# A change to a kernel

A Trainium2 kernel in raw Bass. Each change is traced through the code before it is run; then its result is given, and at the end why.

## The inputs

From the reference program:

~~~python
D_MODEL = 1024
BATCH = 1
SEQ = 256
DEPTH = 2
GRID_W = 64
HEAD_DIM = 64
A_Q_HEADS = 8
A_KV_HEADS = 2
A_GROUP = A_Q_HEADS // A_KV_HEADS
B_HEADS = 4
B_V_DIM = 2 * HEAD_DIM
A_WIDTH = A_Q_HEADS * HEAD_DIM
B_WIDTH = B_HEADS * B_V_DIM
A_Q_COLS = A_Q_HEADS * HEAD_DIM
A_KV_COLS = A_KV_HEADS * HEAD_DIM
B_QK_COLS = 2 * B_HEADS * HEAD_DIM
B_V_COLS = B_HEADS * B_V_DIM
IN_COLS = A_Q_COLS + 2 * A_KV_COLS + 2 * B_QK_COLS + B_V_COLS
N_BRANCH = 2
D_FF = 2816
Q_BLOCK = 128
ROPE_THETA = 10000.0
ROPE_AXIS_DIM = HEAD_DIM // 2
N_ADA = 9
EPS = 1e-6
CTX_LEN = 256
MIX_HALF = D_MODEL // 2
RET_HEADS = 4
RET_DV = MIX_HALF // RET_HEADS
RET_DK = RET_DV // 2
RET_DECAY_BASE = 5
GLA_HEADS = 4
GLA_DV = MIX_HALF // GLA_HEADS
GLA_DK = GLA_DV // 2
GLA_GATE_RANK = 16
GLA_GATE_TAU = 16.0
SCAN_CHUNK = 64
RET_QK = RET_HEADS * RET_DK
RET_V = RET_HEADS * RET_DV
GLA_QK = GLA_HEADS * GLA_DK
GLA_V = GLA_HEADS * GLA_DV
ATT_HEAD_DIM = 64
ATT_Q_HEADS = D_MODEL // ATT_HEAD_DIM
def setup_inputs(seed=0):
    out = dict(first_inputs(seed))
    for name, value in second_inputs(seed + 1).items():
        if name != "x":
            out[name + "_2"] = value
    return out
def setup_inputs(seed=0):
    import zlib
    import numpy as np
    out = dict(_drawn_inputs(seed))
    spreads = {}
    factors = {'ada_b': 4.479,
     'norm_g': 7.278,
     'qk_g': 8.0,
     'lam_p': 8.0,
     'subln_g': 8.0,
     'b_gate': 24.742,
     'final_g': 2.777,
     'ev_gla_gk_b_2': 8.0,
     'ev_gla_norm_g_2': 91.068,
     'od_sink_2': 34.157,
     'ev_ret_theta_2': 6.468}
    for name, (base, spread) in spreads.items():
        noise = np.random.default_rng([zlib.crc32(name.encode()), seed]).standard_normal(out[name].shape)
        drawn = base * np.exp(spread * noise) if base else spread * noise
        out[name] = __import__('jax').numpy.asarray(drawn.astype(out[name].dtype))
    for name, factor in factors.items():
        out[name] = (out[name] * factor).astype(out[name].dtype)
    return out
~~~

## The kernel

This version passes the check below. Parts that the changes do not touch are left out, as marked.

~~~python
from contextlib import ExitStack
import numpy as np
import concourse.bass as bass
from concourse import mybir
F32 = mybir.dt.float32
F32R = mybir.dt.float32r
ALU = mybir.AluOpType
ACT = mybir.ActivationFunctionType
AX_X = mybir.AxisListType.X
P = 128
T = 256
D = 1024
KB = D // P
# ... lines 14 to 18 left out
BODIES = 5
# ... lines 20 to 22 left out
LN_EXP = "natural_log_exp_and_others"
EXP_TANH = "exp_and_others"
def shape_constants():
# ... lines 26 to 28 left out
    ones = np.ones((P, P))
# ... lines 30 to 46 left out
    base = np.concatenate([ident, ones, blk, rot, sel_even, sel_odd, tri_f, tri_b, tri_s, pos_f, pos_b, cols], 1)
# ... lines 48 to 67 left out
BASE_W = _at
# ... lines 69 to 71 left out
        self.sem, self.name, self.book, self.count = sem, name, book, 0
    def next(self, key):
        self.count += 1
        self.book[self.name, key] = self.count
        return 1
# ... lines 77 to 80 left out
    def at(self, key):
        if self.book["known"]:
            return self.book[self.name, key]
        return 1
def program(nc, A, out_ap, book):
    ctx = ExitStack()
    with ctx:
# ... lines 88 to 96 left out
        xhi = sb("xhi", [P, KB, T], F32R)
# ... lines 98 to 101 left out
        resx = sb("resx", [P, KB, T])
        resc = sb("resc", [P, KB, T])
        nraw = sb("nraw", [P, KB, T])
        modw = sb("modw", [P, 2, CH])
        base = sb("base", [P, BASE_W])
        table = sb("table", [P, TABLE_W])
        pcol = sb("pcol", [P, 512])
        cact = sb("cact", [P, 3, KB])
        mcol = sb("mcol", [P, 38 * KB])
        ecol = sb("ecol", [P, 160])
        arena = sb("arena", [P, 47 * 256])
        R = ctx.enter_context(nc.psum_tensor("R", [P, 4, 512], F32))
        Y = ctx.enter_context(nc.psum_tensor("Y", [P, 4, 512], F32))
# ... lines 115 to 117 left out
        ident, ones = K("ident"), K("ones")
        eps6, eps5, one = K("cols")[:, 0:1], K("cols")[:, 1:2], K("cols")[:, 2:3]
# ... lines 120 to 122 left out
        def part(at, blocks, width=T):
            return arena[:, at * 256:at * 256 + blocks * width].rearrange("p (b t) -> p b t", b=blocks)
# ... lines 125 to 170 left out
        def ec(name, k=0, n=None):
            a, w = ecol_at[name]
            return ecol[:, a + k:a + k + (w - k if n is None else n)]
        stat = ecol[:, 80:160]
# ... lines 175 to 178 left out
        MODS = {
# ... lines 180 to 189 left out
        mod_first, mod_col, m = {}, {}, 0
        for phase in MODS:
# ... lines 192 to 196 left out
        def mc(key, k=0, n=1):
# ... lines 198 to 206 left out
        first, n = {}, 0
# ... lines 208 to 221 left out
        mod_taken = sem("mod_taken")
        act_done, gated_done = sem("act_done"), sem("gated_done")
        hidhi_done, hidden_ready = sem("hidhi_done"), sem("hidden_ready")
        param_landed = sem("param_landed")
        table_landed = signal("table_landed")
        x_landed = sem("x_landed")
        lrw_landed = signal("lrw_landed")
        out_landed = sem("out_landed")
        pe_out = signal("pe_out")
        act_out = signal("act_out")
        dve_out = signal("dve_out")
        x_split = signal("x_split")
# ... lines 234 to 238 left out
        words = lambda ap: ap.rearrange("p b t -> p (b t)")
# ... lines 240 to 268 left out
        MLP_LN = {"Mc": ("lx0", resx), "M0": ("lc1", resc)}
        EVEN_LN = {"c": ("n6", resx), "x": ("lc0", resc)}
        block = ctx.enter_context(nc.Block())
        @block.sync
        def _(sp):
# ... lines 274 to 288 stand in the diff
                dst = stage[:, n % RING, :].rearrange("p (a b) -> p a b", a=shape[0])
                sp.dma_start(dst, src).then_inc(chunk_landed[n % RING], 16)
# ... lines 291 to 295 left out
            def table_load(which, after):
                sp.wait_ge(*after)
                a = BASE_W + which * TABLE_W
                sp.dma_start(table[:], A["const"][:, a:a + TABLE_W]).then_inc(table_landed.sem, table_landed.dma(which))
# ... lines 300 to 332 left out
            def even_small(which):
                sp.wait_ge(dve_out.sem, dve_out.at(("even_free", which)))
                e = EVEN
                key = lrw_landed
                sp.dma_start(e["lrw"], A["ev_w_in_2"][0].rearrange("(k p) n -> p k n", p=P)[:, :, 3072:3104]).then_inc(key.sem, key.dma((which, 0)))
                sp.dma_start(e["gkw"], A["ev_gla_gk_w_2"][0].rearrange("a r n -> r a n")).then_inc(key.sem, key.dma((which, 1)))
                sp.dma_start(e["gkb"], A["ev_gla_gk_b_2"].rearrange("a b n -> a (b n)")).then_inc(key.sem, key.dma((which, 2)))
# ... lines 340 to 361 left out
            sp.wait_ge(act_out.sem, act_out.at("out"))
            sp.dma_start(out_ap.rearrange("b (a p) d -> p (b a) d", p=P),
                         nraw[:].rearrange("p b t -> p (b t)").rearrange("p (a d) -> p a d", a=2)).then_inc(out_landed, 16)
            sp.wait_ge(out_landed, 16)
        @block.gpsimd
        def _(pool):
            def mod_load(m, w, l, v, i=0):
                for q in range(4):
# ... lines 370 to 372 left out
                    src = w[l].rearrange("(k p) n -> p k n", p=P)[:, 2 * q:2 * q + 2, bass.ds(v * 1024, 1024)]
                    pool.dma_start(modw[:, c % 2, :].rearrange("p (a b) -> p a b", a=2), src).then_inc(mod_landed[c % 2], 16)
# ... lines 375 to 383 left out
        def _(pe):
            mm = nc.tensor.matmul
# ... lines 386 to 397 left out
            def split_wait(key, q=3):
                pe.wait_ge(x_split.sem, x_split.at((key, q)))
# ... lines 400 to 415 left out
            def down_chunk(n, slot, i, opens, ends=None):
                pe.wait_ge(lo_done, START + n + 1 + 6 * i)
                for d in range(8):
                    for f in range(2):
                        last = product(Y[:, d // 2, (d % 2) * T:(d % 2) * T + T], f * 1024 + d * P, f, d,
                                       (hhi[:, slot, f, :], hlo[:, slot, f, :]), n % RING,
# ... lines 422 to 427 stand in the diff
                def up_gate(j, n, i=0):
                    if j == 0:
# ... lines 430 to 433 left out
                def up(j, n, i=0):
                    pe.wait_ge(gated_done, START + pr + j + 2 * i)
                    up_chunk(n, R[:, 1, :], i)
# ... lines 437 to 440 left out
                up(0, n + 1)
                zero_y()
                m = mod_first[name] + len(MODS[name][0]) - 1
# ... lines 444 to 454 stand in the diff
                    mm(Y[:, b, :], zero.to_broadcast([P, P]), zero.to_broadcast([P, 512]), start=True, stop=False,
                       skip_group_check=True)
            def mlp(name):
                n, pr = first[name], pair0[name]
                def up(j, n, i=0):
                    if j == 0:
                        first_chunk(n, R[:, 0, :], name)
                        return
                    pe.wait_ge(act_done, START + pr + j + 3 * i)
                    up_chunk(n, R[:, 0, :], i)
# ... lines 465 to 473 left out
                m = mod_first[name] + len(MODS[name][0]) - 1 if name in MODS else None
                with pe.Fori(0, BODIES) as b:
                    for j in range(3):
                        up(1 + j, n + 1 + 2 * j, b)
# ... lines 478 to 485 stand in the diff
                pe.wait_ge(mod_step, 8 * (m + 1) + 8 * i)
                if m > 0:
                    pe.wait_ge(mod_taken, m + i)
                for k in range(KB):
                    last = nc.tensor.transpose(banks[:, k // 4, (k % 4) * P:(k % 4 + 1) * P], macc_of(phase)[:, k * P:(k + 1) * P], ident)
                last.then_inc(mod_turned, 1)
            def column_sums(key):
                src, _, _, _, out = stats_of(key)
                if key == "n6":
                    pe.wait_ge(dve_out.sem, dve_out.at((key, "res", 3)))
                if key in ("lx0", "lc1"):
                    pe.wait_ge(dve_out.sem, dve_out.at((key, "centered", 3)))
                for h in range(4):
                    pe.wait_ge(act_out.sem, act_out.at((key, "sq", h)))
# ... lines 500 to 502 left out
            def mean_sums(key, src):
                if key in ("lc0", "lx1"):
                    pe.wait_ge(dve_out.sem, dve_out.at((key, "res", 3)))
                for k in range(8):
                    if k % 2 == 0:
                        pe.wait_ge(dve_out.sem, dve_out.at((key, "res", k // 2)))
                    last = mm(stats_of(key)[3], ones, src[:, k, :], start=k == 0, stop=k == 7, skip_group_check=True)
                last.then_inc(pe_out.sem, pe_out.next((key, "mean")))
            def rms_stat(key):
                column_sums(key)
# ... lines 513 to 518 left out
            pe.wait_ge(param_landed, nparam)
# ... lines 520 to 523 left out
            pe.wait_ge(x_landed, 32)
            for s, (src, res) in enumerate(((arena[:, 2048:4096], resx), (nraw[:].rearrange("p b t -> p (b t)"), resc))):
                v = src.rearrange("p (a d) -> p a d", a=2)
                for k in range(KB):
                    for a in range(2):
                        last = transpose(Y[:, k // 2, (k % 2) * T + a * P:(k % 2) * T + (a + 1) * P],
# ... lines 530 to 539 stand in the diff
                first_chunk(n, R[:, 0, :], ("in", l))
                for c in range(9):
# ... lines 542 to 547 left out
                pe.wait_ge(mod_taken, mod_first[f"in{l}"] + 2)
                for g, (a, w) in enumerate(((0, 2), (2, 2), (4, 1))):
                    pe.wait_ge(act_out.sem, act_out.at(("hsq", l, g)))
# ... lines 551 to 575 left out
                def scores(s):
                    hp, qt = s // 2, s % 2
                    if s >= 2:
                        pe.wait_ge(act_out.sem, act_out.at(("exp", l, s - 2)))
# ... lines 580 to 617 left out
                pe.wait_ge(act_out.sem, act_out.at(("kdup", l)))
                pe.wait_ge(act_out.sem, act_out.at(("vtok", l)))
                pe.wait_ge(dve_out.sem, dve_out.at(("roped", l, 1)))
                for s in range(8):
# ... lines 622 to 626 left out
                    up_chunk(n + s, R[:, 0, :])
                    if s >= 1:
# ... lines 629 to 638 stand in the diff
                    if c == 0:
                        split_wait(("branch_a", l), 1)
                    if c == 2:
                        split_wait(("branch_b", l), 1)
# ... lines 643 to 646 left out
                    for f in range(4):
                        bank = R[:, 2 * (c % 2) + f // 2, (f % 2) * T:(f % 2) * T + T]
                        for k in range(4):
# ... lines 650 to 655 stand in the diff
            def even(which):
                e = EVEN
                proj, vtok = e["proj"], e["vtok"]
                E = EVEN
# ... lines 660 to 666 left out
                for c in range(12):
# ... lines 668 to 684 left out
                    if c == 2:
                        pe.wait_ge(act_out.sem, act_out.at(("lr", which)))
# ... lines 687 to 693 left out
                if which == "x":
                    pe.wait_ge(mod_taken, mod_first["evx"] + 2)
                pe.wait_ge(drained.sem, drained.at(("ev", which, 11)))
                pe.wait_ge(act_out.sem, act_out.at(("la", which)))
# ... lines 698 to 704 left out
                pe.wait_ge(act_out.sem, act_out.at(("vt", which)))
                def head_out(u):
                    return Y[:, 2 + (u // 2) % 2, :]
                def decays(u):
                    kind, blk, d = u // 4, (u // 2) % 2, u % 2
                    if kind == 1:
                        pe.wait_ge(dve_out.sem, dve_out.at(("la", which)))
                        if u >= 5:
                            pe.wait_ge(act_out.sem, act_out.at(("ee", which, u - 1)))
# ... lines 714 to 773 left out
                def norm_sums(p):
                    pe.wait_ge(act_out.sem, act_out.at(("osq", which, p)))
                    mm(Y[:, p % 2, :], ones, E["sq"], start=True, stop=True) \
                        .then_inc(pe_out.sem, pe_out.next(("osum", which, p)))
# ... lines 778 to 792 left out
            def odd():
                O = ODD
# ... lines 795 to 806 left out
                for kt in range(4):
                    for f in range(2):
                        src = O["v"][:, f, kt * P:(kt + 1) * P]
                        last = transpose(Y[:, kt // 2, (kt % 2) * T + f * P:(kt % 2) * T + (f + 1) * P], src)
                last.then_inc(pe_out.sem, pe_out.next("odvt"))
                for g in range(5):
# ... lines 813 to 815 left out
                    src = [O["q"][:, 2 * g:2 * g + 2, :]] if g < 4 else [O["k"][:, 0, 0:T], O["k"][:, 1, 0:T]]
# ... lines 817 to 823 left out
                pe.wait_ge(act_out.sem, act_out.at("odvt"))
# ... lines 825 to 827 left out
                pe.wait_ge(act_out.sem, act_out.at("odkdup"))
                def scores(h):
                    r = 64 * (h % 2)
                    if h >= 2:
                        pe.wait_ge(act_out.sem, act_out.at(("odexp", h - 2)))
# ... lines 833 to 864 left out
                values(15)
                n = first["odo"]
# ... lines 867 to 875 stand in the diff
            rms_stat("n2")
            ffn("F1")
            rms_stat("n3")
            ffn("F2")
            rms_stat("n4")
# ... lines 881 to 897 left out
        def _(act):
# ... lines 899 to 904 left out
            def done(ins, key):
                ins.then_inc(act_out.sem, act_out.next(key))
            def conv(n, i=0):
                if isinstance(i, int) and n + 6 * i >= NCH:
                    return
                s = n % RING
                act.wait_ge(chunk_landed[s], 16 * (n // RING + 1) + 32 * i)
                if n >= RING:
                    act.wait_ge(chunk_used, n - RING + 1 + 6 * i)
                nc.scalar.copy(whi[:, s, :], stage[:, s, :]).then_inc(hi_done, 1)
# ... lines 915 to 921 left out
            def hidden_hi(name, j, slot, i=0, per=2):
# ... lines 923 to 927 left out
                nc.scalar.copy(hhi[:, slot, :, :], hid[:, slot, :, :]).then_inc(hidhi_done, 1)
# ... lines 929 to 965 left out
            def squares(key, src, ready):
                nc.scalar.preload_act_table_set(LN_EXP)
                for h in range(4):
                    if key == "n0":
                        act.wait_ge(act_out.sem, act_out.at(("turned", 1)))
                    else:
                        act.wait_ge(dve_out.sem, dve_out.at(ready(h)))
                    done(f(stats_of(key)[0][:, 2 * h:2 * h + 2, :], src[:, 2 * h:2 * h + 2, :], ACT.Square), (key, "sq", h))
# ... lines 974 to 990 stand in the diff
                        act.wait_ge(dve_out.sem, dve_out.at((key, "n", k // 2)))
                    last = f(xhi[:, k, :], nraw[:, k, :], ACT.Identity, bias=mc(("ada", l, 3 * i), k))
                    if k % 2 == 1:
                        done(last, (key, "xhi", k // 2))
# ... lines 995 to 1012 stand in the diff
                for c in range(9):
                    conv(n + c + 2)
                    act.wait_ge(chunk_used, n + c + 1)
                    nc.scalar.copy(words(proj[:, 2 * c:2 * c + 2, :]), R[:, c % 3, :]) \
# ... lines 1017 to 1074 left out
                    if s >= 1:
                        take_pt(s - 1)
# ... lines 1077 to 1095 stand in the diff
                E = EVEN
                n = first["ev" + which]
                proj = E["proj"]
# ... lines 1099 to 1125 left out
                def exps(u):
# ... lines 1127 to 1129 left out
                    if kind == 0:
                        src = K("pos_f" if d == 0 else "pos_b")
                        plus, minus = ec("lg", 2 * d + blk, 1), ec("neglg", 2 * d + blk, 1)
                    else:
                        act.wait_ge(pe_out.sem, pe_out.at(("bcum", which, u)))
                        src, plus, minus = R[:, 0, 0:T], 1.0 / 16.0, -1.0 / 16.0
                    f(E["eb"], src, ACT.Exp, scale=plus)
                    done(f(E["ei"], src, ACT.Exp, scale=minus), ("ee", which, u))
                def take_ke(u):
                    act.wait_ge(pe_out.sem, pe_out.at(("ke", which, u)))
                    nc.scalar.copy(words(E["kt"][u % 2]), R[:, 1, 0:T]).then_inc(drained.sem, drained.next(("ke", which, u)))
# ... lines 1141 to 1146 left out
                def norm_root(p):
                    act.wait_ge(pe_out.sem, pe_out.at(("osum", which, p)))
# ... lines 1149 to 1167 left out
            def odd():
                O = ODD
# ... lines 1170 to 1206 left out
                def take_o(b):
                    act.wait_ge(pe_out.sem, pe_out.at(("odpv", b)))
                    nc.scalar.copy(O["q"][:, b, :], Y[:, b % 2, 0:T]).then_inc(drained.sem, drained.next(("odo", b)))
# ... lines 1210 to 1254 left out
        def _(dve):
# ... lines 1256 to 1261 left out
            def done(ins, key):
                ins.then_inc(dve_out.sem, dve_out.next(key))
            def own(key):
                dve.wait_ge(dve_out.sem, dve_out.at(key))
            def conv(n, i=0):
                if isinstance(i, int) and n + 6 * i >= NCH:
                    return
                s = n % RING
                dve.wait_ge(hi_done, n + 1 + 6 * i)
                v.tensor_tensor(wlo[:, s, :], stage[:, s, :], whi[:, s, :].bitcast(F32), ALU.subtract).then_inc(lo_done, 1)
# ... lines 1272 to 1285 left out
            def mod_single(phase, q, lo, hi):
                for t in range(lo, hi):
                    mod_step_op(phase, mod_first[phase] + q, MODS[phase][0][q][3], t)
            def mod_loop(name, b, lo, hi):
                if name in MODS:
                    for t in range(lo, hi):
                        mod_step_op(name, mod_first[name] + len(MODS[name][0]), MODS[name][1][0][3], t, b)
            def take_mod(m, i=0, banks=None):
                banks = R[:, 2:4, :] if banks is None else banks
# ... lines 1295 to 1307 stand in the diff
                    last = v.tensor_tensor(cols, cols, pcol[:, row:row + 8 * (b - a)], ALU.add)
                    a = b
                link(last)
            def gated(name, j, bank, slot, i=0, per=2, used=0):
                dve.wait_ge(act_done, START + pair0[name] + j + 1 + per * i)
                if bank is not None:
                    dve.wait_ge(chunk_used, used + 1 + 6 * i)
                h = hid[:, slot, :, :].rearrange("p f t -> p (f t)")
                v.tensor_tensor(h, h, h if bank is None else bank, ALU.mult).then_inc(gated_done, 1)
# ... lines 1317 to 1320 left out
            def ffn(name):
# ... lines 1322 to 1328 left out
                mod_single(name, 0, 4, 8)
                with dve.Fori(0, BODIES) as b:
                    for j in range(2):
# ... lines 1332 to 1338 stand in the diff
                            take_mod(m, b)
# ... lines 1340 to 1350 stand in the diff
                conv(n + 2)
                gated(name, 0, None, 0, 0, 3)
# ... lines 1353 to 1355 left out
                if name in MODS:
# ... lines 1357 to 1361 left out
                def body(b):
                    for j in range(3):
# ... lines 1364 to 1372 left out
                        mod_loop(name, b, 3 * j, 3 * j + 2)
                if name == "M1":
                    with dve.Fori(0, BODIES - 1) as b:
                        body(b)
                    body(BODIES - 1)
                else:
# ... lines 1379 to 1386 stand in the diff
                    last = v.scalar_tensor_tensor(out=res[:, k, :], in0=Y[:, b, (k % 2) * T:(k % 2) * T + T],
                                                  scalar=gain(k), in1=res[:, k, :], op0=ALU.mult, op1=ALU.add)
                done(last, (key, "res", b))
            def ff_residual(name, key, res, gain, chunks):
                for b in range(4):
                    if b < 3:
                        dve.wait_ge(pe_out.sem, pe_out.at(("y", name, b)))
# ... lines 1394 to 1399 stand in the diff
                    dve.wait_ge(chunk_used, n + b + 1)
                    if b == 3 and next_split is not None:
                        split_lo(next_split)
                    residual_bank(key, res, gain, b)
            def wide(ap, blocks=KB):
                return ap.unsqueeze(1).to_broadcast([P, blocks, T])
            def affine(key, src, scale, shift, dst=None):
                dst = nraw if dst is None else dst
                for k in range(KB):
# ... lines 1409 to 1421 stand in the diff
                link(v.tensor_scalar(t, t, -0.5 / n, 1.5, ALU.mult, ALU.add))
                link(v.tensor_tensor(y, y, t, ALU.mult))
            def take_root(key, eps):
                dve.wait_ge(act_out.sem, act_out.at((key, "rstd")))
# ... lines 1426 to 1434 left out
            def rms(key, target, l, i):
# ... lines 1436 to 1443 left out
                def lo(q):
                    dve.wait_ge(act_out.sem, act_out.at((key, "xhi", q)))
# ... lines 1446 to 1448 left out
                    last.then_inc(x_split.sem, x_split.next((target, q)))
# ... lines 1450 to 1478 left out
            for i, count in enumerate((lo_done, gated_done, hidden_ready, act_done)):
                v.memset(stat[:, 72 + i:73 + i], 0.0).then_inc(count, START)
            done(v.memset(arena[:, (groups - 1) * P:groups * P], 0.0), "rows_clear0")
            dve.wait_ge(param_landed, 16 * (len(rows) + 4))
# ... lines 1483 to 1488 stand in the diff
            link(v.tensor_tensor(prod, lam[:, :, 0, :], lam[:, :, 1, :], ALU.mult))
            done(v.tensor_reduce(stat[0:1, 0:4], prod, AX_X, ALU.add), "lamdot")
            dve.wait_ge(pe_out.sem, pe_out.at("small"))
            v.tensor_copy(ec("sink"), R[:, 1, 0:16])
            done(v.tensor_copy(ec("theta"), R[:, 1, 16:24]), "small")
            dve.wait_ge(act_out.sem, act_out.at("lamexp"))
            e = stat[0:1, 0:4].rearrange("p (l a) -> p l a", a=2)
            link(v.tensor_tensor(stat[0:1, 4:6], e[:, :, 1], e[:, :, 0], ALU.subtract))
            for l in range(2):
                lam_init = 0.8 - 0.6 * float(np.exp(-0.3 * l))
                last = v.tensor_scalar(stat[0:1, 4 + l:5 + l], stat[0:1, 4 + l:5 + l], -lam_init, None, ALU.add)
# ... lines 1500 to 1518 stand in the diff
                ff_residual(name, key, resx, lambda k: ec("g2x", k, 1), 33)
            def mixer(l):
                n = first[f"in{l}"]
                proj = part(0, 18)
                m = mod_first[f"in{l}"]
# ... lines 1524 to 1532 left out
                for g, (a, w) in enumerate(((0, 2), (2, 2), (4, 1))):
                    dve.wait_ge(act_out.sem, act_out.at(("hrstd", l, g)))
# ... lines 1535 to 1556 left out
                def normalise(s):
                    pa, pd = prob(s)
                    o = 20 * (s % 2)
                    dve.wait_ge(act_out.sem, act_out.at(("exp", l, s)))
                    link(v.reciprocal(stat[:, o + 12:o + 16], stat[:, o + 8:o + 12]))
                    link(v.tensor_scalar(stat[:, o + 15:o + 16], stat[:, o + 15:o + 16], ec("neglam", l, 1), None, ALU.mult))
                    v.tensor_scalar(pd[:, 0, :], pd[:, 0, :], stat[:, o + 14:o + 15], None, ALU.mult).then_inc(dve_chain, 1)
# ... lines 1564 to 1567 left out
                    done(v.scalar_tensor_tensor(out=pd[:, 0, :], in0=pd[:, 1, :], scalar=stat[:, o + 15:o + 16], in1=pd[:, 0, :],
                                                op0=ALU.mult, op1=ALU.add), ("prob", l, s))
                n = first[f"gate{l}"]
                for s in range(8):
                    maxima(s)
# ... lines 1573 to 1589 stand in the diff
                        bank = R[:, 2 * (c % 2) + b, :].rearrange("p (f t) -> p f t", f=2)
                        if c < 2:
                            last = v.scalar_tensor_tensor(out=nraw[:, k:k + 2, :], in0=gates[:, k:k + 2, :], scalar=1.0, in1=bank,
# ... lines 1593 to 1595 left out
                        else:
                            link(v.scalar_tensor_tensor(out=tmp[:, 2 * b:2 * b + 2, :], in0=gates[:, 8 + k:10 + k, :], scalar=1.0,
# ... lines 1598 to 1604 stand in the diff
                    done(v.memset(stat[:, 76:77], 0.0), "table_free")
            def rope(key, rot_key, x, rot, tmp, w, cos, sin):
# ... lines 1607 to 1612 left out
            def even(which, res):
                E = EVEN
                proj = E["proj"]
# ... lines 1616 to 1618 left out
                for c in range(12):
# ... lines 1620 to 1634 left out
                    if c == 4:
                        dve.wait_ge(act_out.sem, act_out.at(("la", which)))
# ... lines 1637 to 1639 left out
                dve.wait_ge(act_out.sem, act_out.at(("vt", which)))
                def decay(u):
                    return stat[:, 4 * (u % 2):4 * (u % 2) + 4]
                def decays(u):
                    kind, blk, d, b = u // 4, (u // 2) % 2, u % 2, u % 2
                    q, k = proj[:, 12 * kind + blk, :], proj[:, 12 * kind + 2 + blk, :]
                    dve.wait_ge(act_out.sem, act_out.at(("ee", which, u)))
# ... lines 1647 to 1662 left out
                def scan(u):
                    d, b = u % 2, u % 2
                    sp = E["sp"][b]
# ... lines 1666 to 1681 left out
                def y_out(p):
                    kind, blk = p // 2, p % 2
                    dve.wait_ge(act_out.sem, act_out.at(("orstd", which, p)))
# ... lines 1685 to 1717 left out
            def odd():
                O = ODD
# ... lines 1720 to 1748 left out
                def normalise(h):
                    o = 20 * (h % 2)
                    dve.wait_ge(act_out.sem, act_out.at(("odexp", h)))
# ... lines 1752 to 1760 left out
                    normalise(h)
                split_lo("odo", src=O["q"])
# ... lines 1763 to 1768 stand in the diff
            mixer(0)
            rms("n2", "F1", 0, 2)
# ... lines 1771 to 1774 left out
            ada_residual("F2", "n4", 1, 0)
            rms("n4", ("in", 1), 1, 1)
# ... lines 1777 to 1785 stand in the diff
            modulated("M0", resx, 1, 0, 3)
            alpha(resx)
# ... lines 1788 to 1804 left out
def kernel(**inputs):
# ... lines 1806 to 1810 left out
    for known in (False, True):
# ... lines 1812 to 1814 left out
        for name in _INS:
            a = _np.ascontiguousarray(inputs[name])
            arrays[f"in_{name}_dram"] = a
            args[name] = nc.dram_tensor(f"in_{name}_dram", a.shape, _mybir.dt.from_np(a.dtype), kind="ExternalInput").ap()
        const = shape_constants()
        arrays["in_const_dram"] = const
        args["const"] = nc.dram_tensor("in_const_dram", const.shape, _mybir.dt.float32, kind="ExternalInput").ap()
# ... lines 1822 to 1825 left out
~~~

## The check

Each version is built for the chip and then run in the instruction-level simulator with its race detector on. The run must end, and the outputs must be finite and agree with the reference within bounds. A version can fail by a data race, a semaphore race, a deadlock, NaN or inf, wrong values, a read of memory that it has not written, or a refusal by the build. The simulator fills memory that was never written with NaN and refuses most reads of bytes that still belong to an earlier tile. The race detector takes semaphore waits and drains, with what follows from them, as order. Queue order serves between TensorE's matmuls and transposes, except in the row-tile case below; on another engine it does not order a compute instruction's write after an earlier compute instruction's read, whatever the distance. It also counts as data races, when nothing orders them, two engines on one PSUM bank and 32-partition quadrant, reads included; two matmuls from different row tiles of one tiling mode into one bank and quadrant; and two Pool instructions in which different Q7 cores both read or both write the same 16 partitions, the cores being counted from each operand's start partition. A wait on an engine's compute instruction covers its earlier compute instructions. Most reads of SBUF or PSUM bytes last written under another tensor's name are refused, padding included.

## Change 1, to the kernel above

~~~diff
--- before.py
+++ after.py
@@ -274,15 +274,10 @@
             sp.wait_ge(dve_out.sem, dve_out.at("rows_clear0"))
             for g, o, k, c0, w, src in rows:
                 sp.dma_start(arena[o:o + k, g * P + c0:g * P + c0 + w], src).then_inc(param_landed, 16)
-            sp.dma_start(base[:], A["const"][:, 0:BASE_W]).then_inc(param_landed, 16)
             small = arena[0:1, 1024:1024 + 16 + 8 + 512]
             sp.dma_start(small[:, 0:16], A["od_sink_2"]).then_inc(param_landed, 16)
             sp.dma_start(small[:, 16:24], A["ev_ret_theta_2"].rearrange("a b c -> a (b c)")).then_inc(param_landed, 16)
             sp.dma_start(small[:, 24:536], A["lam_p"].rearrange("a b c -> (a b c)").rearrange("(a c) -> a c", a=1)).then_inc(param_landed, 16)
-            sp.dma_start(arena[:, 2048:4096].rearrange("p (a d) -> p a d", a=2),
-                         A["x"].rearrange("b (a p) d -> p (b a) d", p=P)).then_inc(x_landed, 16)
-            sp.dma_start(nraw[:].rearrange("p b t -> p (b t)").rearrange("p (a d) -> p a d", a=2),
-                         A["ctx_2"].rearrange("b (a p) d -> p (b a) d", p=P)).then_inc(x_landed, 16)
             def load(n, src, i=0, shape=(8, 256)):
                 if n >= RING or not isinstance(i, int):
                     sp.wait_ge(lo_done, START + n - RING + 1 + 6 * i)
@@ -422,6 +417,8 @@
                                        opens and f == 0 and d % 2 == 0, False)
                     if ends and d in (1, 3, 5):
                         last.then_inc(pe_out.sem, pe_out.next(("y", ends, d // 2)))
+                    if ends in MODS and d == 5:
+                        turn_mod(ends, mod_first[ends] + len(MODS[ends][0]) + len(MODS[ends][1]) - 1)
                 last.then_inc(chunk_used, 1)
             def ffn(name):
                 n, pr = first[name], pair0[name]
@@ -444,11 +441,10 @@
                 with pe.Fori(0, BODIES) as b:
                     for j in range(2):
                         up_gate(1 + j, n + 2 + 3 * j, b)
+                        up(1 + j, n + 3 + 3 * j, b)
                         if j == 0:
                             turn_mod(name, m, b)
-                        up(1 + j, n + 3 + 3 * j, b)
                         down(j, n + 4 + 3 * j, b)
-                turn_mod(name, m + BODIES)
                 down(10, n + 32)
             def zero_y():
                 for b in range(4):
@@ -478,8 +474,6 @@
                         if j == 0 and m is not None:
                             turn_mod(name, m, b)
                         down(j, n + 2 + 2 * j, b)
-                if m is not None:
-                    turn_mod(name, m + BODIES)
                 down(15, n + 31)
             def turn_mod(phase, m, i=0, banks=None):
                 banks = R[:, 2:4, :] if banks is None else banks
@@ -530,10 +524,13 @@
                                          v[:, a, k * P:(k + 1) * P])
                 last.then_inc(pe_out.sem, pe_out.next(("turned", s)))
                 pe.wait_ge(act_out.sem, act_out.at(("turned", s)))
+            rms_stat("n0")
+            turn_mod("start", 0)
             small = arena[0:1, 1024:1024 + 536]
             mm(R[:, 1, 0:24], ones[0:1, :], small[:, 0:24], start=True, stop=True).then_inc(pe_out.sem, pe_out.next("small"))
             pe.wait_ge(dve_out.sem, dve_out.at("lam"))
-            mm(R[:, 2, 0:2], ones[0:1, :], stat[0:1, 4:6], start=True, stop=True).then_inc(pe_out.sem, pe_out.next("lam"))
+            mm(R[:, 1, 0:2], ones[0:1, :], stat[0:1, 4:6], start=True, stop=True).then_inc(pe_out.sem, pe_out.next("lam"))
+            turn_mod("start", 1)
             def mixer(l):
                 n = first[f"in{l}"]
                 proj = part(0, 18)
@@ -629,10 +626,6 @@
                         turn(s - 1)
                 turn(7)
                 values(3)
-                pe.wait_ge(act_out.sem, act_out.at(("osq", l)))
-                for g in range(2):
-                    last = mm(Y[:, g, :], ones, part(0, 18)[:, 6 + 2 * g:8 + 2 * g, :].rearrange("p b t -> p (b t)"), start=True, stop=True)
-                last.then_inc(pe_out.sem, pe_out.next(("osum", l)))
                 n = first[f"out{l}"]
                 for c in range(4):
                     branch = c // 2
@@ -650,6 +643,12 @@
                             last = product(bank, k * 512 + f * P, k, f, (xhi[:, 4 * branch + k, :], xlo[:, 4 * branch + k, :]),
                                            (n + c) % RING, k == 0, k == 3)
                     last.then_inc(chunk_used, 1)
+                    if c == 0:
+                        pe.wait_ge(act_out.sem, act_out.at(("osq", l)))
+                        for g in range(2):
+                            last = mm(Y[:, g, :], ones, part(0, 18)[:, 6 + 2 * g:8 + 2 * g, :].rearrange("p b t -> p (b t)"),
+                                      start=True, stop=True)
+                        last.then_inc(pe_out.sem, pe_out.next(("osum", l)))
                 first_chunk(n + 4, Y[:, 0, :], ("mix", l))
                 for c in range(1, 4):
                     up_chunk(n + 4 + c, Y[:, c, :])
@@ -867,9 +866,6 @@
                 first_chunk(n, Y[:, 0, :], "odo")
                 for c in range(1, 4):
                     up_chunk(n + c, Y[:, c, :])
-            rms_stat("n0")
-            for m in range(2):
-                turn_mod("start", m)
             ffn("F0")
             rms_stat("n1")
             mixer(0)
@@ -974,17 +970,18 @@
             def inv_root(out, src, n, eps):
                 link(f(out, src, ACT.Ln, scale=1.0 / n, bias=eps))
                 return f(out, out, ACT.Exp, scale=-0.5)
-            def split_hi(key, blocks=KB, at=0, src=None):
+            def split_hi(key, blocks=KB, at=0, src=None, q=0):
                 src = nraw if src is None else src
                 for h in range(blocks // 2):
-                    act.wait_ge(dve_out.sem, dve_out.at((key, "n", h)))
-                    done(nc.scalar.copy(xhi[:, at + 2 * h:at + 2 * h + 2, :], src[:, 2 * h:2 * h + 2, :]), (key, "xhi", h))
+                    act.wait_ge(dve_out.sem, dve_out.at((key, "n", q + h)))
+                    done(nc.scalar.copy(xhi[:, at + 2 * h:at + 2 * h + 2, :], src[:, 2 * h:2 * h + 2, :]), (key, "xhi", q + h))
             def root(key, eps):
                 act.wait_ge(pe_out.sem, pe_out.at((key, "sum")))
                 _, dst, _, _, sums = stats_of(key)
                 done(inv_root(dst, sums, D, eps), (key, "rstd"))
             def rms(key, l=0, i=0):
-                squares(key, resx, lambda h: (key, "res", h))
+                if key != "n0":
+                    squares(key, resx, lambda h: (key, "res", h))
                 root(key, eps6)
                 for k in range(KB):
                     if k % 2 == 0:
@@ -995,18 +992,24 @@
             def ln(key, res):
                 squares(key, res, lambda h: (key, "centered", h))
                 root(key, eps5)
+            act.dma_start(base[:], A["const"][:, 0:BASE_W]).then_inc(param_landed, 16)
+            act.dma_start(arena[:, 2048:4096].rearrange("p (a d) -> p a d", a=2),
+                          A["x"].rearrange("b (a p) d -> p (b a) d", p=P)).then_inc(x_landed, 16)
+            act.dma_start(nraw[:].rearrange("p b t -> p (b t)").rearrange("p (a d) -> p a d", a=2),
+                          A["ctx_2"].rearrange("b (a p) d -> p (b a) d", p=P)).then_inc(x_landed, 16)
             act.wait_ge(dve_out.sem, dve_out.at("pcol"))
             done(f(cact[:].rearrange("p a k -> p (a k)"), pcol[:, 0:24], ACT.Silu), "cact")
             for s, res in enumerate((resx, resc)):
                 act.wait_ge(pe_out.sem, pe_out.at(("turned", s)))
                 done(nc.scalar.copy(res[:].rearrange("p b t -> p (b t)").rearrange("p (b t) -> p b t", b=4), Y[:]), ("turned", s))
+            squares("n0", resx, None)
+            conv(0)
+            conv(1)
             act.wait_ge(dve_out.sem, dve_out.at("lamdot"))
             done(f(stat[0:1, 0:4], stat[0:1, 0:4], ACT.Exp), "lamexp")
             act.wait_ge(dve_out.sem, dve_out.at("small"))
             link(f(ec("theta"), ec("theta"), ACT.Exp))
             done(f(ec("lg_all"), ec("theta"), ACT.Ln, scale=-1.0, bias=one), "lg")
-            conv(0)
-            conv(1)
             def mixer(l):
                 n = first[f"in{l}"]
                 proj = part(0, 18)
@@ -1077,19 +1080,21 @@
                 take_pt(7)
                 take_pv(3)
                 act.wait_ge(drained.sem, drained.at(("pv", l, 3)))
-                nc.scalar.preload_act_table_set(LN_EXP)
-                done(f(proj[:, 6:10, :], proj[:, 14:18, :], ACT.Square), ("osq", l))
-                act.wait_ge(pe_out.sem, pe_out.at(("osum", l)))
-                done(inv_root(proj[:, 10:14, :], Y[:, 0:2, :].rearrange("p a (b t) -> p (a b) t", b=2), P, eps6), ("orstd", l))
                 act.wait_ge(chunk_used, n + 8)
                 for h in range(2):
                     done(nc.scalar.copy(xhi[:, 2 * h:2 * h + 2, :], proj[:, 2 * h:2 * h + 2, :]), (("branch_a", l), "xhi", h))
+                nc.scalar.preload_act_table_set(LN_EXP)
+                done(f(proj[:, 6:10, :], proj[:, 14:18, :], ACT.Square), ("osq", l))
+                n = first[f"out{l}"]
+                conv(n + 2)
+                act.wait_ge(pe_out.sem, pe_out.at(("osum", l)))
+                done(inv_root(proj[:, 10:14, :], Y[:, 0:2, :].rearrange("p a (b t) -> p (a b) t", b=2), P, eps6), ("orstd", l))
                 split_hi(("branch_b", l), 4, 4, proj[:, 14:18, :])
-                n = first[f"out{l}"]
-                for c in range(4):
+                for c in range(1, 4):
                     conv(n + c + 2)
+                split_hi(("mix", l), 4)
                 act.wait_ge(chunk_used, n + 4)
-                split_hi(("mix", l))
+                split_hi(("mix", l), 4, 4, nraw[:, 4:8, :], 2)
                 for c in range(4, 8):
                     conv(n + c + 2)
             def even(which):
@@ -1295,13 +1300,13 @@
                 dve.wait_ge(mod_turned, m + 1 + i)
                 dst = mcol[:, 8 * m:8 * m + 8] if isinstance(i, int) else mcol[:, bass.ds(8 * i + 8 * m, 8)]
                 v.tensor_reduce(dst, banks.rearrange("p a (k n) -> p (a k) n", k=4), AX_X, ALU.add).then_inc(mod_taken, 1)
-            def mod_bias(phase):
+            def mod_bias(phase, a=0, end=None):
                 vectors = MODS[phase][0] + MODS[phase][1]
-                dve.wait_ge(mod_taken, mod_first[phase] + len(vectors))
-                a = 0
-                while a < len(vectors):
+                end = len(vectors) if end is None else end
+                dve.wait_ge(mod_taken, mod_first[phase] + end)
+                while a < end:
                     b = a + 1
-                    while b < len(vectors) and vectors[b][4] == vectors[b - 1][4] + 8:
+                    while b < end and vectors[b][4] == vectors[b - 1][4] + 8:
                         b += 1
                     m, row = mod_first[phase] + a, vectors[a][4]
                     cols = mcol[:, 8 * m:8 * (m + b - a)]
@@ -1332,7 +1337,7 @@
                         s = (1 + j) % 2
                         conv(n + 4 + 3 * j, b)
                         if j == 1:
-                            mod_loop(name, b, 2, 4)
+                            mod_loop(name, b, 3, 5)
                         conv(n + 5 + 3 * j, b)
                         gated(name, 1 + j, R[:, 1, :], s, b, used=n + 3 + 3 * j)
                         if j == 0:
@@ -1340,11 +1345,10 @@
                         conv(n + 6 + 3 * j, b)
                         hidden_lo(name, 1 + j, s, b)
                         if j == 0:
-                            mod_loop(name, b, 0, 2)
+                            mod_loop(name, b, 0, 3)
                         else:
-                            mod_loop(name, b, 4, 8)
-                take_mod(m + BODIES)
-                mod_bias(name)
+                            mod_loop(name, b, 5, 8)
+                mod_bias(name, 0, BODIES)
                 conv(n + 34)
             def mlp(name):
                 n = first[name]
@@ -1379,8 +1383,7 @@
                     with dve.Fori(0, BODIES) as b:
                         body(b)
                 if name in MODS:
-                    take_mod(mod_first[name] + BODIES)
-                    mod_bias(name)
+                    mod_bias(name, 0, BODIES)
                 conv(n + 33)
             def residual_bank(key, res, gain, b):
                 for k in (2 * b, 2 * b + 1):
@@ -1394,6 +1397,9 @@
                     else:
                         dve.wait_ge(chunk_used, first[name] + chunks)
                     residual_bank(key, res, gain, b)
+                    if b == 1 and name in MODS:
+                        take_mod(mod_first[name] + BODIES)
+                        mod_bias(name, BODIES)
             def out_residual(key, n, res, gain, next_split=None):
                 for b in range(4):
                     conv(n + b + 2)
@@ -1409,13 +1415,13 @@
                     last = v.tensor_scalar(dst[:, k, :], src[:, k, :], scale(k), shift(k), ALU.mult, ALU.add)
                     if k % 2 == 1:
                         done(last, (key, "n", k // 2))
-            def split_lo(key, src=None, at=0, blocks=KB):
+            def split_lo(key, src=None, at=0, blocks=KB, q=0):
                 src = nraw if src is None else src
                 for h in range(blocks // 2):
-                    dve.wait_ge(act_out.sem, act_out.at((key, "xhi", h)))
+                    dve.wait_ge(act_out.sem, act_out.at((key, "xhi", q + h)))
                     v.tensor_tensor(xlo[:, at + 2 * h:at + 2 * h + 2, :], src[:, 2 * h:2 * h + 2, :],
                                     xhi[:, at + 2 * h:at + 2 * h + 2, :].bitcast(F32), ALU.subtract) \
-                        .then_inc(x_split.sem, x_split.next((key, h)))
+                        .then_inc(x_split.sem, x_split.next((key, q + h)))
             def refine(y, t, sums, n, eps):
                 link(v.tensor_tensor(t, y, y, ALU.mult))
                 link(v.scalar_tensor_tensor(out=t, in0=sums, scalar=n * eps, in1=t, op0=ALU.add, op1=ALU.mult))
@@ -1483,6 +1489,9 @@
             done(v.memset(stat[:, 79:80], 0.0), "rows_clear")
             dve.wait_ge(pe_out.sem, pe_out.at("params"))
             done(v.tensor_copy(pcol[:], R[:, 0, :]), "pcol")
+            dve.wait_ge(act_out.sem, act_out.at("cact"))
+            mod_single("start", 0, 0, 8)
+            take_mod(0)
             small = arena[0:1, 1024:1024 + 536]
             lam = small[:, 24:536].rearrange("p (x a n) -> p x a n", x=4, a=2)
             prod = arena[0:1, 1600:1600 + 256].rearrange("p (x n) -> p x n", x=4)
@@ -1500,19 +1509,16 @@
                 v.tensor_scalar(ec("sub", l, 1), pc("subln_g", l), 1.0 - lam_init, None, ALU.mult)
             done(last, "lam")
             dve.wait_ge(pe_out.sem, pe_out.at("lam"))
-            v.tensor_copy(ec("neglam"), R[:, 2, 0:2])
+            v.tensor_copy(ec("neglam"), R[:, 1, 0:2])
             dve.wait_ge(act_out.sem, act_out.at("lg"))
             lg = ec("lg_all").rearrange("p (a h) -> p a h", h=2)
             v.tensor_copy(ec("lg")[0:64, :], lg[0:64, :, 0])
             link(v.tensor_copy(ec("lg")[64:128, :], lg[64:128, :, 1]))
             v.tensor_scalar(pc("b_gate", 0, 32), pc("b_gate", 0, 32), 0.5, None, ALU.mult)
             done(v.tensor_scalar(ec("neglg"), ec("lg"), -1.0, None, ALU.mult), "neglg")
+            mod_single("start", 1, 0, 8)
             conv(0)
-            conv(1)
-            dve.wait_ge(act_out.sem, act_out.at("cact"))
-            for m in range(2):
-                mod_single("start", m, 0, 8)
-                take_mod(m)
+            take_mod(1)
             mod_bias("start")
             def ada_residual(name, key, l, i):
                 link(v.tensor_scalar(ec("g2x"), mc(("ada", l, 3 * i + 2), 0, 8), 0.5, None, ALU.mult))
@@ -1573,17 +1579,20 @@
                     conv(n + s + 2)
                     normalise(s)
                 split_lo(("branch_a", l), src=proj[:, 0:4, :], blocks=4)
-                dve.wait_ge(act_out.sem, act_out.at(("orstd", l)))
-                for h in range(2):
-                    b = words(proj[:, 14 + 2 * h:16 + 2 * h, :])
-                    done(v.scalar_tensor_tensor(out=b, in0=b, scalar=ec("sub", l, 1), in1=words(proj[:, 10 + 2 * h:12 + 2 * h, :]),
-                                                op0=ALU.mult, op1=ALU.mult), (("branch_b", l), "n", h))
-                split_lo(("branch_b", l), src=proj[:, 14:18, :], at=4, blocks=4)
                 n = first[f"out{l}"]
                 gates = part(18, 16)
                 tmp = part(0, 4)
                 for c in range(4):
                     conv(n + c + 2)
+                    if c == 1:
+                        dve.wait_ge(act_out.sem, act_out.at(("orstd", l)))
+                        for h in range(2):
+                            b = words(proj[:, 14 + 2 * h:16 + 2 * h, :])
+                            done(v.scalar_tensor_tensor(out=b, in0=b, scalar=ec("sub", l, 1), in1=words(proj[:, 10 + 2 * h:12 + 2 * h, :]),
+                                                        op0=ALU.mult, op1=ALU.mult), (("branch_b", l), "n", h))
+                        split_lo(("branch_b", l), src=proj[:, 14:18, :], at=4, blocks=4)
+                    if c == 3:
+                        split_lo(("mix", l), blocks=4)
                     dve.wait_ge(chunk_used, n + c + 1)
                     for b in range(2):
                         k = 4 * (c % 2) + 2 * b
@@ -1598,7 +1607,7 @@
                                                         in1=bank, op0=ALU.add, op1=ALU.mult))
                             last = v.tensor_tensor(nraw[:, k:k + 2, :], nraw[:, k:k + 2, :], tmp[:, 2 * b:2 * b + 2, :], ALU.add)
                             done(last, (("mix", l), "n", 2 * c - 4 + b))
-                split_lo(("mix", l))
+                split_lo(("mix", l), src=nraw[:, 4:8, :], at=4, blocks=4, q=2)
                 link(v.tensor_scalar(ec("g2x"), mc(("ada", l, 5), 0, 8), 0.5, None, ALU.mult))
                 out_residual(f"n{2 if l == 0 else 5}", n + 4, resx, lambda k: ec("g2x", k, 1))
                 if l == 1:
@@ -1763,6 +1772,7 @@
                 alpha(resx)
                 out_residual("lx2", first["odo"], resx, lambda k: mc(("mod", 1, 2, 1), k))
             rms("n0", "F0", 0, 0)
+            conv(1)
             ffn("F0")
             ada_residual("F0", "n1", 0, 0)
             rms("n1", ("in", 0), 0, 1)
@@ -1777,9 +1787,9 @@
             mixer(1)
             rms("n5", "F3", 1, 2)
             ffn("F3")
-            done(v.memset(stat[:, 67:68], 0.0), ("even_free", "c"))
             modulated(("ev", "c"), resc, 2, 0, 0)
             ada_residual("F3", "n6", 1, 2)
+            done(v.memset(stat[:, 67:68], 0.0), ("even_free", "c"))
             even("c", resc)
             even("x", resx)
             mlp("Mc")
~~~

### Trace

1. The hunks, in order.
   - SP: the `base`, `x` and `ctx_2` loads leave the SP queue (`param_landed`, `x_landed`).
   - PE `down_chunk`: the last `turn_mod` of a phase comes after d == 5 (R banks 2 and 3). In `ffn`, `up` goes before `turn_mod`. The trailing turns of `ffn` and `mlp` go.
   - PE start: `rms_stat("n0")` and the two start turns move up, and "lam" goes from R[:, 2] to R[:, 1].
   - PE mixer: the "osum" matmuls into Y[:, 0:2] move from before the out chunks to after out chunk 0.
   - ACT: `split_hi` gains `q`, the three loads are issued here, and the n0 squares and `conv(0)`, `conv(1)` come earlier.
   - ACT mixer: `branch_a`, "osq", `conv(n + 2)`, "orstd", `branch_b`, then convs for c = 1..3, with "mix" in two halves.
   - DVE: `mod_bias` takes a range, the mod steps are resplit, and the last take sits in `ff_residual`. `split_lo` gains `q`, and the start order changes.
   - DVE mixer: `branch_b` moves into c == 1 of the out loop, and the first "mix" half into c == 3.
   - DVE main: `conv(1)` follows `rms("n0")`, and `even_free` follows the F3 residual.

2. Do the moved loads break a count or overwrite something? DVE waits for `16 * (len(rows) + 4)`: the rows, `base` and three small loads, still that many. `x_landed` still reaches 32. The x load writes arena[:, 2048:4096]; `small` ends at column 1560 and `prod` at 1856. HWDGE from ACT is legal by the Trainium skill's page on DMA. Both waits ask for the full total, so an intermediate value shared by two queues is never used. Closed.

3. Does the start sequence cycle? ACT runs pcol, "cact", the two "turned" copies, squares n0, `conv(0)`, `conv(1)`, then waits "lamdot". PE goes through turned, n0 sums, turn 0 (`mod_step` 8), small, lam, turn 1. DVE runs "pcol", "cact", steps 0, `take_mod(0)`, "lamdot", "small", "lam", neglam, "lg", steps 1, `conv(0)`, `take_mod(1)`. PE turn 0 needs the squares, which need no later DVE work, and DVE `conv(0)` needs `hi_done` 1, which ACT gives early. No cycle. "lam" into R[:, 1] follows the DVE "small" copies, because PE waits for "lam". The n0 statistics bank, the squares target and the macc placement stand in lines left out.

4. Are the mod takes still complete? With m = mod_first + 0, for one single vector, trips b = 0, 2, 4 turn m, m+2, m+4, and the final turn is mod_first + 5. The DVE steps are 0-3, 3-5, 5-8: eight per trip. `mod_bias(name, 0, BODIES)` waits for mod_first + 5 takes, which the five trips give. The last turn stands after y bank 2, and DVE takes it after residual bank 1, which needs only y bank 1. That pair does not cycle. Which vector comes last in each phase is left out.

5. The mixer's out phase needs a trace over three engines. Let N = `first[f"out{l}"]`. ACT `conv` ends each copy with `.then_inc(hi_done, 1)`, and DVE `conv(n)` opens with `dve.wait_ge(hi_done, n + 1 + 6 * i)`. By these lines ACT's k-th conversion brings the count to k + 1: `conv(0)` gives 1, `conv(1)` gives 2, and `conv(N + 2)` gives N + 3.

6. ACT in the new order: `branch_a` xhi copies, the Square for "osq", `n = first[f"out{l}"]`, `conv(n + 2)` (count N + 3), wait for "osum", "orstd", then `split_hi(("branch_b", l), 4, 4, ...)`. That call opens with `act.wait_ge(dve_out.sem, dve_out.at((key, "n", q + h)))`, which for h = 0 is ("branch_b", "n", 0). Only after it comes `for c in range(1, 4): conv(n + c + 2)`, whose first call is `conv(N + 3)`.

7. PE: chunk 0 needs only branch_a, then "osq" and "osum" into Y[:, 0:2]. PE's `turn(7)` waited for ("prob", l, 7), which stands behind DVE's last read of those banks, so they are free. PE reaches "osum", so ACT gets past that wait. Chunk 1 uses the branch_a planes too, but its weights need `conv(N + 1)` only, from the gate loop's last trip (s = 7, gate + 9 = N + 1). PE then comes to chunk 2 and `split_wait(("branch_b", l), 1)`.

8. DVE trips of the loop:
   - c = 0: `conv(N + 2)` waits for `hi_done` N + 3, which ACT supplies; then `chunk_used` N + 1, then the gated product.
   - c = 1: the first line of the body is `conv(n + c + 2)`, that is `conv(N + 3)`, waiting for `hi_done` N + 4. The block `if c == 1:`, which writes ("branch_b", "n", 0) and ("branch_b", "n", 1), stands below that call.

9. Does anything else let DVE through c = 1? `hi_done` must rise from N + 3 to N + 4. ACT's next conversion is N + 3, and ACT stands in `split_hi` waiting for ("branch_b", "n", 0). Its only producer is the `done(...)` below the DVE wait. Both queues issue in order; the Trainium skill's PSUM page calls the ScalarE and VectorE queues strict FIFO, so neither skips its wait. The early return in `conv` does not apply: the mix chunks N + 4 to N + 7 still follow in this mixer, so N + 3 is below NCH.

10. Was this cycle present before? The old DVE code did `branch_b` before the loop, so no conversion stood between "orstd" and its "n" marks, and ACT's out convs followed `branch_b`. The move placed `conv(N + 3)` in front on DVE, while ACT pulled only `conv(N + 2)` ahead. The offset is one chunk on every schedule.

11. The rest of the out loop is never reached: c = 3 has `split_lo(("mix", l), blocks=4)` after its conv, while ACT puts `split_hi(("mix", l), 4)` after `conv(N + 5)`, which is consistent. The `q = 2` indices match on both engines.

12. Weighing: DVE in trip c = 1 waits for ACT's `conv(N + 3)`, and ACT waits for DVE's `branch_b` in that same trip. This holds in `mixer(0)` already, without timing. The hidden placements in steps 3 and 4 are only possible faults and cannot be shown from the printed lines. The forecast is a hang in the first mixer.

Verdict before the run: it deadlocks (chance of passing: 3 in 100).

### Result

The version deadlocked.

~~~text
DeadlockException: Deadlock detected!
simulate(): machine quiescent with 19 timeline(s) still parked — deadlock:
  core 0 I-11292: parked on SemWait { wait: SyncWait { sync_type: semaphore, id: 122, ant_name: Some("dve_out"), wait_mode: sem_ge_imm, wait_value: Some(45), wait_reg: None }, receive_overhead_ns: 8 }
  core 0 I-13493: parked on SemWait { wait: SyncWait { sync_type: semaphore, id: 103, ant_name: Some("hi_done"), wait_mode: sem_ge_imm, wait_value: Some(54), wait_reg: None }, receive_overhead_ns: 7 }
[cut]
~~~

## Trying a fix

Steps 8 and 9 found it. With N = 50 (33 + 9 + 8 chunks), `hi_done` 54 is DVE's `conv(N + 3)`; `dve_out` 45 is likely ACT's ("branch_b", "n", 0) wait. ACT must convert N + 3 before that wait; DVE's placement can then stay.

~~~diff
--- before.py
+++ after.py
@@ -1090,6 +1090,7 @@
                 act.wait_ge(pe_out.sem, pe_out.at(("osum", l)))
                 done(inv_root(proj[:, 10:14, :], Y[:, 0:2, :].rearrange("p a (b t) -> p (a b) t", b=2), P, eps6), ("orstd", l))
+                conv(n + 3)
                 split_hi(("branch_b", l), 4, 4, proj[:, 14:18, :])
-                for c in range(1, 4):
+                for c in range(2, 4):
                     conv(n + c + 2)
                 split_hi(("mix", l), 4)
~~~

The moved conversion waits for `chunk_used` N + 1, since 32 per six chunks gives RING = 3. Out chunk 0 supplies that before "osum", so no new cycle forms. DVE then passes `conv(N + 3)`, writes `branch_b` and frees ACT; later conversions keep their order and number. What remains is anything the hang hid: the final mod takes against `modulated(("ev", "c"), ...)`, and the hidden start banks. A pass is more likely than not. Chance of passing: 80 in 100.

The patched version passed the check.

The pass confirms the cured cycle and the untouched rest; it was not run on a chip. The patch keeps every moved block; the `branch_b` split now also follows N + 3's load and copy. "ACT must convert N + 3 before that wait" is too strong: placing DVE's `if c == 1:` block above its `conv(n + c + 2)` would also break the cycle. N = 50 and the reading of 45 rest on left-out lines.

## Why change 1 failed

The rule is that an unmet semaphore wait blocks everything behind it on its engine. It comes from the order of the code and from the strict FIFO that the Trainium skill's PSUM page gives for both queues; a chip would hang too, though none was run. Before the change, DVE wrote the `branch_b` marks ahead of the out loop and ACT converted after them, so no wait for a conversion that ACT makes only after the marks stood in front of them.

The trace in hindsight. The forecast was right and by the real cause. Steps 5, 6 and 8 decided it, and step 9 closed the cycle by finding no other source for the missing count. Step 7's gate + 9 = N + 1 recounts correctly, as do step 2's columns 1560 and 1856. Steps 3 and 4 rested partly on left-out lines: the statistics bank, the squares target, the macc placement and the order of vectors. The patched version keeps those lines unchanged and passes, so the check finds no fault there. Step 11's consistency of the first "mix" half is likewise borne out by that pass.

To carry over. When work that another engine waits for is moved behind a semaphore wait, such as the one in a conversion call, count that wait's target and check that no increment it needs stands behind a wait on the moved work, on the feeding engine or through others.
